# A change to a kernel

A Trainium2 kernel in Tile. Each change is traced through the code before it is run; then its result is given, and at the end why.

## The inputs

From the reference program:

~~~python
D_MODEL = 1024
BATCH = 1
SEQ = 256
DEPTH = 1
D_MIX = D_MODEL
HEAD_DIM = 64
NSA_HEADS = 8
NSA_KV_HEADS = 2
NSA_WIDTH = NSA_HEADS * HEAD_DIM
KV_W = NSA_KV_HEADS * HEAD_DIM
CONV_GROUPS = 8
CONV_WIDTH = D_MIX - NSA_WIDTH
CONV_K = 3
CMP_BLK = 32
CMP_STRIDE = 16
SEL_BLK = 64
SEL_TOPN = 8
WINDOW = 512
Q_BLK = 64
FORCE_SCORE = 1e4
REL_BUCKETS = 32
REL_MAX_DIST = 128
PEER_HEADS = 8
PEER_NKEYS = 128
PEER_EXPERTS = PEER_NKEYS * PEER_NKEYS
PEER_QDIM = 128
PEER_TOPK = 16
PEER_CHUNK = 128
EPS = 1e-6
IN_SIZES = (NSA_WIDTH, KV_W, KV_W, KV_W, KV_W, KV_W, KV_W, NSA_HEADS * 3,
            CONV_WIDTH, CONV_WIDTH, CONV_WIDTH)
IN_COLS = sum(IN_SIZES)
SPLIT_POINTS = tuple(int(v) for v in np.cumsum(IN_SIZES)[:-1])
kernel_name = 'hybrid_nsa_shortconv_peer'
_drawn_inputs = setup_inputs
def setup_inputs(seed: int = 0) -> dict:
    key = jax.random.key(seed)
    ks = jax.random.split(key, 24)
    L, D, dh = DEPTH, D_MODEL, HEAD_DIM
    def nrm(k, shape, s):
        return jax.random.normal(k, shape, jnp.float32) * s
    def gain(k, shape):
        return 1.0 + 0.05 * jax.random.normal(k, shape, jnp.float32)
    return {
        'x': nrm(ks[0], (BATCH, SEQ, D), 1.0),
        'c': nrm(ks[1], (BATCH, D), 1.0),
        'ln_mix_g': gain(ks[2], (L, D)),
        'ln_ffn_g': gain(ks[3], (L, D)),
        'w_mod': nrm(ks[4], (L, D, 6 * D), 0.5 * D ** -0.5),
        'b_mod': nrm(ks[5], (L, 6 * D), 0.02),
        'w_in': nrm(ks[6], (L, D, IN_COLS), D ** -0.5),
        'cmp_pe_k': nrm(ks[7], (L, CMP_BLK, dh), 0.1),
        'cmp_pe_v': nrm(ks[8], (L, CMP_BLK, dh), 0.1),
        'cmp_wk1': nrm(ks[9], (L, CMP_BLK * dh, dh), (CMP_BLK * dh) ** -0.5),
        'cmp_wk2': nrm(ks[10], (L, dh, dh), dh ** -0.5),
        'cmp_wv1': nrm(ks[11], (L, CMP_BLK * dh, dh), (CMP_BLK * dh) ** -0.5),
        'cmp_wv2': nrm(ks[12], (L, dh, dh), dh ** -0.5),
        'conv_w': nrm(ks[13], (L, CONV_K, 1, CONV_WIDTH), CONV_K ** -0.5),
        'norm_attn_g': gain(ks[14], (L, NSA_WIDTH)),
        'norm_conv_g': gain(ks[15], (L, CONV_WIDTH)),
        'w_out': nrm(ks[16], (L, D_MIX, D), D_MIX ** -0.5),
        'peer_wq': nrm(ks[17], (L, D, PEER_HEADS * PEER_QDIM), D ** -0.5),
        'peer_keys': nrm(ks[18], (L, PEER_HEADS, 2, PEER_NKEYS, PEER_QDIM // 2), (PEER_QDIM // 2) ** -0.5),
        'peer_u': nrm(ks[19], (L, PEER_EXPERTS, D), D ** -0.5),
        'peer_v': nrm(ks[20], (L, PEER_EXPERTS, D), PEER_HEADS ** -0.5),
        'rel_table': nrm(ks[21], (REL_BUCKETS, NSA_HEADS), 0.5),
        'ln_final_g': gain(ks[22], (D,)),
    }
def setup_inputs(seed=0):
    import zlib
    import numpy as np
    out = dict(_drawn_inputs(seed))
    spreads = {}
    factors = {'ln_ffn_g': 4.015,
     'cmp_pe_k': 8.0,
     'cmp_pe_v': 3.886,
     'norm_attn_g': 4.927,
     'norm_conv_g': 4.572}
    for name, (base, spread) in spreads.items():
        noise = np.random.default_rng([zlib.crc32(name.encode()), seed]).standard_normal(out[name].shape)
        drawn = base * np.exp(spread * noise) if base else spread * noise
        out[name] = __import__('jax').numpy.asarray(drawn.astype(out[name].dtype))
    for name, factor in factors.items():
        out[name] = (out[name] * factor).astype(out[name].dtype)
    return out
~~~

## The kernel

This version passes the check below. Parts that the changes do not touch are left out, as marked.

~~~python
import math
from contextlib import ExitStack
from itertools import chain, zip_longest
import numpy as np
import concourse.bass as bass
import concourse.tile as tile
from concourse import mybir
from concourse.masks import make_identity
F32 = mybir.dt.float32
F32R = mybir.dt.float32r
F16 = mybir.dt.float16
I32 = mybir.dt.int32
U32 = mybir.dt.uint32
AF = mybir.ActivationFunctionType
OP = mybir.AluOpType
AX = mybir.AxisListType.X
PSUM = bass.MemoryType.PSUM
DRAM = bass.MemoryType.DRAM
T = 256
D = 1024
KT_ = 8
H = 8
NE = 128
XA = 74
EPS = 1e-6
NEG = -1e30
FREE = 1.3
GSC = 2.0 ** 15
(V_C, V_G1, V_G2, V_SH1, V_SC1, V_SH2, V_SC2) = range(0, 56, 8)
V_GA, V_GC, V_CW = 56, 60, 64
NVEC = 76
def layer(nc, tc, d, dbg=None):
    V, S, G, E, Q = nc.vector, nc.scalar, nc.gpsimd, nc.tensor, nc.sync
    es = ExitStack()
    def pool(name, bufs=1, space=None, stack=es, side=None):
        kw = {"space": space} if space is not None else {}
        if side:
            kw["side"] = side
        return stack.enter_context(tc.tile_pool(name=name, bufs=bufs, **kw))
    def show(name, ap):
        if dbg and name in dbg:
            Q.dma_start(dbg[name], ap)
    def mm(out, lhsT, rhs, start, stop):
        E.matmul(out, lhsT, rhs, start=start, stop=stop)
    es.enter_context(tc.manual_schedule())
# ... lines 46 to 48 left out
    def weights(src, n=D):
        raw = wst.tile([128, n], F32, name="wraw", bufs=4)
        Q.dma_start(raw, src)
        return raw
    def split(raw, name="w", p=wst, bufs=3):
        n = raw.shape[1]
        hi = p.tile([128, n], F32R, name=name + "hi", tag=name + "hi", bufs=bufs)
        lo = p.tile([128, n], F32R, name=name + "lo", bufs=bufs)
        if act_busy[0]:
            act_busy[0] -= 1
            V.tensor_copy(hi, raw)
        else:
            S.copy(hi, raw)
        V.tensor_sub(lo, raw, hi.bitcast(F32))
        return hi, lo
# ... lines 64 to 71 left out
    act_busy = [0]
    def ahead(n=3):
        while order and len(ready) < n:
            src, w = order.pop(0)
            ready.append(split(weights(src, w)))
    def next_weights():
        ahead()
        return ready.pop(0)
# ... lines 80 to 83 left out
    aw = pool("awork", stack=fs)
    ps = pool("psf", space=PSUM, stack=fs)
    vec = const.tile([128, NVEC], F32, name="vec")
    S.dma_start(vec, d["vec"])
    xn = f.tile([128, 2, D], F32, name="x")
    for a in range(2):
        Q.dma_start(xn[:, a], d["x"][a * 128:(a + 1) * 128])
    rel = f.tile([33, H], F32, name="rel")
    V.memset(rel, NEG)
    S.dma_start(rel[:32], d["rel"])
    oneh = f.tile([33, 384], F32, name="oneh")
    S.dma_start(oneh, d["oneh"])
    S.preload_act_table_set("natural_log_exp_and_others")
    ones = const.tile([128, 128], F32, name="ones")
    V.memset(ones, 1.0)
    ident = const.tile([128, 128], F32, name="ident")
    make_identity(nc, ident)
    def rstd_steps(out, sums, n, name, rest=None, p=None):
        w = sums.shape[1]
        t = (p or aw).tile([128, 4, w], F32, name=name, bufs=1)
# ... lines 104 to 116 left out
        yield
    def rstd(*args):
        for _ in rstd_steps(*args):
            pass
    cact = const.tile([128, KT_], F32, name="cact")
    ct = f.tile([128, KT_], F32, name="ct")
    S.activation(ct, vec[:, V_C:V_C + 8], AF.Exp, scale=-1.0)
    V.tensor_scalar(ct, ct, 1.0, None, op0=OP.add)
    V.reciprocal(ct, ct)
    V.tensor_mul(cact, vec[:, V_C:V_C + 8], ct)
    def mod_tile(j, k):
        return d["w_mod"][k * 128:(k + 1) * 128, j * D:(j + 1) * D]
    def gather_mod(acc, w, k):
        if k == 0:
            V.tensor_scalar(acc, w, cact[:, 0:1], None, op0=OP.mult)
        else:
            V.scalar_tensor_tensor(acc, w, cact[:, k:k + 1], acc, op0=OP.mult, op1=OP.add)
    def mod_cols(acc, k0, k1):
        p = ps.tile([128, k1 - k0], F32, name="pj", bufs=2)
        for k in range(k0, k1):
            E.matmul(p[:, k - k0:k - k0 + 1], acc[:, k * 128:(k + 1) * 128], ones[:, 0:1], start=k == k0,
                     stop=k == k1 - 1, skip_group_check=True)
        return p
    def mod_vec(j, acc, vb):
        o = const.tile([128, KT_], F32, name="mod%d" % j)
        V.tensor_add(o, mod_cols(acc, 0, KT_), vec[:, vb:vb + KT_])
        return o
    def row_bias(row, out, queue=Q):
        queue.dma_start(out, bass.AP(tensor=d["rows"].tensor, offset=d["rows"].offset + row * D, ap=[[0, 128], [1, D]]))
    def mod_rows(acc, out, bias, psp, tag):
        for n in range(2):
            p = psp.tile([128, 512], F32, name=tag, bufs=2)
            mm(p, ones, acc[:, n * 512:(n + 1) * 512], True, True)
            V.tensor_add(out[:, n * 512:(n + 1) * 512], p, bias[:, n * 512:(n + 1) * 512])
    def macc():
        return f.tile([128, D], F32, name="macc", bufs=4)
    ms1 = f.tile([128, 2], F32, name="ms1")
    r1 = f.tile([128, 2], F32, name="r1")
    xs = [macc() for a in range(2)]
    for a in range(2):
        S.activation(xs[a], xn[:, a], AF.Square, accum_out=ms1[:, a:a + 1])
    rstd(r1, ms1, D, "rs1")
    xT = f.tile([128, KT_, T], F32, name="xT", tag="xT")
    for a in range(2):
        S.activation(xs[a], xn[:, a], AF.Copy, scale=r1[:, a:a + 1])
    for k in range(0, KT_, 2):
        pt = ps.tile([128, 2, T], F32, name="sc", bufs=2)
        for kk in range(2):
            for a in range(2):
                E.transpose(pt[:, kk, a * 128:(a + 1) * 128], xs[a][:, (k + kk) * 128:(k + kk + 1) * 128], ident)
        S.copy(xT[:, k:k + 2], pt)
    skew = dram.tile([128, 384], F32, name="skew")
    rels = f.tile([33, 16, H], F32, name="rels")
    V.tensor_scalar(rels, rel.unsqueeze(1).to_broadcast([33, 16, H]), -1.0, None, op0=OP.mult)
    p = ps.tile([128, 384], F32, name="sc", bufs=2)
    mm(p, rels.rearrange("p r h -> p (r h)"), oneh, True, True)
    sk = f.tile([128, 384], F32, name="sk")
    S.copy(sk, p)
    S.dma_start(skew, sk)
    Wb = f.tile([128, H, T], F32, name="Wb")
    acc = macc()
    for k in range(KT_):
        gather_mod(acc, weights(mod_tile(1, k)), k)
    A1 = const.tile([128, KT_], F32, name="A1")
    sh1 = const.tile([128, KT_], F32, name="sh1")
    pA = mod_cols(acc, 0, KT_)
    acc = macc()
    for k in range(KT_ - 1):
        gather_mod(acc, weights(mod_tile(0, k)), k)
        if k == 4:
            V.tensor_add(A1, pA, vec[:, V_SC1:V_SC1 + KT_])
            V.scalar_tensor_tensor(A1, A1, 1.0, vec[:, V_G1:V_G1 + 8], op0=OP.add, op1=OP.mult)
    w = weights(mod_tile(0, KT_ - 1))
    for k0, k1 in ((0, 2), (2, KT_)):
        cs = slice(k0 * 128, k1 * 128)
        V.scalar_tensor_tensor(acc[:, cs], w[:, cs], cact[:, KT_ - 1:KT_], acc[:, cs], op0=OP.mult, op1=OP.add)
    ahead(1)
    hT = [hp_.tile([128, KT_, T], F32R, name=n) for n in ("hhi", "hlo")]
    for k0, k1 in ((0, 2), (2, KT_)):
        V.tensor_add(sh1[:, k0:k1], mod_cols(acc, k0, k1), vec[:, V_SH1 + k0:V_SH1 + k1])
        for k in range(k0, k1, 2):
            t = aw.tile([128, 2, T], F32, name="ht", tag="pts", bufs=2)
            for i in range(2):
                S.activation(hT[0][:, k + i], xT[:, k + i], AF.Identity, scale=A1[:, k + i:k + i + 1],
                             bias=sh1[:, k + i:k + i + 1])
            V.tensor_scalar(t[:, 0], xT[:, k], A1[:, k:k + 1], sh1[:, k:k + 1], op0=OP.mult, op1=OP.add)
            S.activation(t[:, 1], xT[:, k + 1], AF.Identity, scale=A1[:, k + 1:k + 2], bias=sh1[:, k + 1:k + 2])
            for i in range(2):
                V.tensor_sub(hT[1][:, k + i], t[:, i], hT[0][:, k + i].bitcast(F32))
    def prod3(out, whi, wlo, k_w, k_h, first, last, n=T, off=0):
        hh, hl = hT[0][:, k_h, off:off + n], hT[1][:, k_h, off:off + n]
        mm(out, whi[:, k_w * 128:(k_w + 1) * 128], hh, first, False)
        mm(out, whi[:, k_w * 128:(k_w + 1) * 128], hl, False, False)
        mm(out, wlo[:, k_w * 128:(k_w + 1) * 128], hh, False, last)
    accs = {j: macc() for j in (2, 3, 4)}
    def side_mods():
        tiles = [(j, k) for j in (2, 3, 4) for k in range(KT_)]
        def load(n):
            if n < len(tiles):
                w = f.tile([128, D], F32, name="mraw", bufs=2)
                (Q if n < 2 else G).dma_start(w, mod_tile(*tiles[n]))
                loaded.append(w)
        loaded = []
        load(0)
        load(1)
        yield
        for n, (j, k) in enumerate(tiles):
            gather_mod(accs[j], loaded.pop(0), k)
            load(n + 2)
            yield
    side = side_mods()
    nside = [-1]
    def more_side(n):
        while nside[0] < n:
            next(side, None)
            nside[0] += 1
    def project():
        whi, wlo = next_weights()
        p = ps.tile([128, T], F32, name="pj", bufs=2)
        for k in range(KT_):
            prod3(p, whi, wlo, k, k, k == 0, k == KT_ - 1)
        return p
    KT = f.tile([128, 528], F32, name="KT")
    vc = f.tile([64, 64], F32, name="vc")
    cw1 = [f.tile([128, 16, 64], F32, name="cw1%d" % s, tag="wohi", bufs=4) for s in range(2)]
    cw2 = f.tile([64, 2, 64], F32, name="cw2")
    Ys = []
    for s in range(2):
        Y = f.tile([128, 4, 144], F32, name="Y%d" % s)
# ... lines 246 to 249 left out
        for g in range(2):
            for a in range(2):
                S.copy(Y[a * 64:(a + 1) * 64, g, 0:128], pv[g * 64:(g + 1) * 64, a])
        Ys.append(Y)
        if s == 0:
            for i in range(2):
                Q.dma_start(cw1[i], d["cw1"][:, i])
            Q.dma_start(cw2, d["cw2"])
    def compress(s):
        hp = ps.tile([64, 4, 2, 16], F32, name="pt", bufs=1)
        for j in range(16):
            ya = Ys[s][:, :, j:j + 128].rearrange("p g (n e) -> p g n e", e=8)[:, :, :, 0]
            mm(hp, cw1[s][:, j, :], ya.unsqueeze(2).to_broadcast([128, 4, 2, 16]), j == 0, j == 15)
        yield
        z = aw.tile([64, 4, 2, 16], F32, name="cz", bufs=2)
        S.copy(z[:, 0:3], hp[:, 0:3])
        t = aw.tile([64, 5, 2, 16], F32, name="cg", bufs=2)
        V.tensor_scalar(t[:, 0], z[:, 0:2, 0], z[:, 2, 0, 0:1], None, op0=OP.add)
        V.tensor_mul(t[:, 1], t[:, 0], t[:, 0])
        V.tensor_scalar(t[:, 1], t[:, 1], 0.044715, 1.0, op0=OP.mult, op1=OP.add)
        V.tensor_mul(t[:, 1], t[:, 1], t[:, 0])
        yield
        S.activation(t[:, 2], t[:, 1], AF.Exp, scale=-2.0 * math.sqrt(2.0 / math.pi))
        V.tensor_scalar(t[:, 2], t[:, 2], 1.0, None, op0=OP.add)
        V.reciprocal(t[:, 3], t[:, 2])
        hid = f.tile([64, 2, 32], F32, name="hid%d" % s)
        G.memset(hid, 0.0)
        V.tensor_mul(hid[:, :, 0:15], t[:, 0, :, 0:15], t[:, 3, :, 0:15])
        yield
        p = ps.tile([128, 128], F32, name="pt", bufs=1)
        if s == 0:
            for g in range(2):
                mm(p[g * 64:(g + 1) * 64, 0:16], cw2[:, 0], hid[:, g, 0:16], True, True)
            S.copy(KT[:, 0:16], p[:, 0:16])
        else:
            mm(p[0:64, 0:64], hid, cw2[:, 1], True, True)
            S.copy(vc, p[0:64, 0:64])
        yield
    qT = f.tile([128, 4, T], F32, name="qT")
    def query(c):
        p = project()
        yield
        S.activation(qT[:, c], p, AF.Copy, scale=-0.125)
        yield
    def keys(i):
        p = project()
        yield
        S.copy(KT[:, i:i + T], p)
        yield
    def run(*gens):
        for _ in zip_longest(*gens):
            pass
    com = [compress(s) for s in range(2)]
    more_side(0)
    for i, steps in enumerate((query(0), query(1), query(2), query(3), keys(16), keys(272))):
        next(steps)
        if i < 4:
            next(com[0])
        if i == 1:
            for j in range(0, 128, 16):
                Q.dma_start(Wb[j:j + 16], bass.AP(tensor=skew.tensor, offset=skew.offset + 127 - j,
                                                  ap=[[384 * H - 1, 16], [384, H], [1, T]]))
        next(steps)
        if i >= 3:
            next(com[1])
        more_side(i + 1)
    Pc = [f.tile([128, 2, 32], F32, name="Pc%d" % i) for i in range(2)]
    for t in Pc:
        G.memset(t, 0.0)
    gate = f.tile([128, 2, 24], F32, name="gate")
    vg = f.tile([128, 2, 256], F32, name="vg")
    class Unit:
        def __init__(self, c, qt):
            self.c, self.qt = c, qt
            self.nk, self.ncm = 128 * (qt + 1), 15 if qt else 7
            self.heads, self.PT = [], []
        def scores(self, g):
            c, nk = self.c, self.nk
            gs = slice(g * 64, (g + 1) * 64)
            sc = ps.tile([128, 2, 512], F32, name="sc", bufs=2)
            qa = qT[gs, c, self.qt * 128:(self.qt + 1) * 128]
            mm(sc[:, 0, 0:16 + nk], qa, KT[gs, 0:16 + nk], True, True)
            mm(sc[:, 1, 16:16 + nk], qa, KT[gs, 272:272 + nk], True, True)
            Sb = aw.tile([128, 2, T], F32, name="Sb", bufs=3)
            Sc = aw.tile([128, 16], F32, name="Sc", bufs=4)
            m = aw.tile([128, 3, 3], F32, name="sm", bufs=4)
            self.heads.append((sc, Sb, Sc, m))
        def exps(self, g):
            nk, ncm, h = self.nk, self.ncm, g * 4 + self.c
            sc, Sb, Sc, m = self.heads[g]
            k0 = 31 if self.qt else 159
            for b in range(2):
                V.tensor_tensor_reduce(Sb[:, b, :nk], sc[:, b, 16:16 + nk], Wb[:, h, T - nk:], 1.0, -NEG,
                                       OP.add, OP.min, m[:, 0, b + 1:b + 2])
            V.tensor_tensor_reduce(Sc[:, :ncm], sc[:, 0, :ncm], Wb[:, h, k0:k0 + 16 * (ncm - 1) + 1:16], 1.0, -NEG,
                                   OP.add, OP.min, m[:, 0, 0:1])
            for b in range(2):
                S.activation(Sb[:, b, :nk], Sb[:, b, :nk], AF.Exp, scale=-1.0, bias=m[:, 0, b + 1:b + 2],
                             accum_out=m[:, 1, b + 1:b + 2])
            S.activation(Sc[:, :ncm], Sc[:, :ncm], AF.Exp, scale=-1.0, bias=m[:, 0, 0:1], accum_out=m[:, 1, 0:1])
        def weigh(self):
            nk, ncm = self.nk, self.ncm
            for g in range(2):
                h = g * 4 + self.c
                sc, Sb, Sc, m = self.heads[g]
                V.reciprocal(m[:, 2], m[:, 1])
                V.tensor_mul(m[:, 2], m[:, 2], gate[:, self.qt, h * 3:h * 3 + 3])
                V.tensor_scalar(Pc[self.qt][:, g, :ncm], Sc[:, :ncm], m[:, 2, 0:1], None, op0=OP.mult)
                for b in range(2):
                    V.tensor_scalar(Sb[:, b, :nk], Sb[:, b, :nk], m[:, 2, b + 1:b + 2], None, op0=OP.mult)
        def turn(self, g):
            qt, Sb = self.qt, self.heads[g][1]
            pt = ps.tile([128, 2, qt + 1, 128], F32, name="pt", bufs=1)
            for b in range(2):
                for kt in range(qt + 1):
                    E.transpose(pt[:, b, kt], Sb[:, b, kt * 128:(kt + 1) * 128], ident)
            pts = aw.tile([128, 2, qt + 1, 128], F32, name="pts", bufs=2)
            S.copy(pts, pt)
            self.PT.append(pts)
        def turn_compressed(self):
            pct = ps.tile([64, 128], F32, name="pt", bufs=1)
            E.transpose(pct, Pc[self.qt].rearrange("p g n -> p (g n)"), ident)
            self.pcs = aw.tile([64, 128], F32, name="pcs", bufs=2)
            S.copy(self.pcs, pct)
        def values(self, oT):
            qt, ncm = self.qt, self.ncm
            for g in range(2):
                o = oT[g * 64:(g + 1) * 64, qt * 128:(qt + 1) * 128]
                mm(o, vc[g * 32:g * 32 + ncm], self.pcs[g * 32:g * 32 + ncm], True, False)
                for b in range(2):
                    for kt in range(qt + 1):
                        mm(o, vg[:, kt, b * 128 + g * 64:b * 128 + (g + 1) * 64], self.PT[g][:, b, kt], False,
                           b == 1 and kt == qt)
    units = [Unit(c, qt) for c in range(4) for qt in range(2)]
    for g in range(2):
        units[0].scores(g)
    pv = [ps.tile([128, 280], F32, name="pj", bufs=2) for a in range(2)]
    for k in range(0, KT_, 2):
        whi, wlo = next_weights()
        if k == 2:
            for g in range(2):
                units[0].exps(g)
        if k == 4:
            next(com[1])
        if k in (0, 4):
            more_side(nside[0] + 1)
        for kk in range(2):
            for a in range(2):
                hh, hl = (hT[i][:, k + kk, a * 128:(a + 1) * 128] for i in range(2))
                wh, wl = (w[:, kk * 280:(kk + 1) * 280] for w in (whi, wlo))
                mm(pv[a], hh, wh, k + kk == 0, False)
                mm(pv[a], hh, wl, False, False)
                mm(pv[a], hl, wh, False, k + kk == KT_ - 1)
    for a in range(2):
        S.activation(gate[:, a], pv[a][:, 256:280], AF.Exp, scale=-1.0)
        S.copy(vg[:, a], pv[a][:, :256])
    V.tensor_scalar(gate, gate, 1.0, None, op0=OP.add)
    V.reciprocal(gate, gate)
    rowi = f.tile([128, 1], F32, name="rowi")
    G.iota(rowi, pattern=[[0, 1]], base=0, channel_multiplier=1, allow_small_or_imprecise_dtypes=True)
    V.tensor_scalar(rowi, rowi, 31.0, None, op0=OP.is_ge)
    V.tensor_scalar(gate[:, 0, 0:24:3], gate[:, 0, 0:24:3], rowi, None, op0=OP.mult)
    mc = [f.tile([128, 4, T], F32R, name="mchi"), f.tile([128, 4, T], F32R, name="mclo")]
    sums = [f.tile([128, T], F32, name="sumc"), f.tile([128, T], F32, name="suma")]
    def square(i, c, src):
        if c == 0:
            S.activation(sums[i], src, AF.Square)
        else:
            t = aw.tile([128, T], F32, name="sq", bufs=2)
            S.activation(t, src, AF.Square)
            V.tensor_add(sums[i], sums[i], t)
    def group_rstd(i, name):
        p = ps.tile([128, 2], F32, name="pj", bufs=2)
        for a in range(2):
            mm(p[:, a:a + 1], sums[i][:, a * 128:(a + 1) * 128], ones[:, 0:1], True, True)
        r = f.tile([128, 2], F32, name=name)
        rstd(r, p, 512, name + "t")
        return r
    def out_weights(k):
        return split(weights(d["w_out"][k]), "wo", f, 4)
    def out_products(m, w, a, c0, c1):
        p = ps.tile([128, c1 - c0], F32, name="pj", bufs=2)
        ts = slice(a * 128, (a + 1) * 128)
        for k in range(4):
            mm(p, m[0][:, k, ts], w[k][0][:, c0:c1], k == 0, False)
            mm(p, m[0][:, k, ts], w[k][1][:, c0:c1], False, False)
            mm(p, m[1][:, k, ts], w[k][0][:, c0:c1], False, k == 3)
        return p
    gt1 = f.tile([128, D], F32, name="gt1")
    def add_out(p, r, a, c0, c1):
        t = aw.tile([128, c1 - c0], F32, name="cot", bufs=2)
        V.scalar_tensor_tensor(t, p, r[:, a:a + 1], gt1[:, c0:c1], op0=OP.mult, op1=OP.mult)
        V.tensor_add(xn[:, a, c0:c1], xn[:, a, c0:c1], t)
    def conv():
        bias = aw.tile([128, D], F32, name="mbias", tag="junk", bufs=1)
        row_bias(0, bias)
        w = []
        zs = [aw.tile([128, 2 + T], F32, name="cvz%d" % i) for i in range(2)]
        for z in zs:
            V.memset(z[:, 0:2], 0.0)
        for c in range(4):
            p = project()
            yield
            chs = aw.tile([128, T], F32, name="chs", bufs=2)
            S.copy(chs, p)
            if c > 1:
                w.append(out_weights(2 + 2 * (c - 2) + 2))
            yield
            p = project()
            yield
            z = zs[c % 2]
            V.tensor_mul(z[:, 2:], p, chs)
            y = aw.tile([128, T], F32, name="cvy", bufs=2)
            cw = lambda i: vec[:, V_CW + i * 4 + c:V_CW + i * 4 + c + 1]
            V.tensor_scalar(y, z[:, 2:], cw(2), None, op0=OP.mult)
            V.scalar_tensor_tensor(y, z[:, 1:1 + T], cw(1), y, op0=OP.mult, op1=OP.add)
            V.scalar_tensor_tensor(y, z[:, 0:T], cw(0), y, op0=OP.mult, op1=OP.add)
            if c > 1:
                w.append(out_weights(2 + 2 * (c - 2) + 3))
            yield
            p = project()
            yield
            oc = aw.tile([128, T], F32, name="oc", bufs=1)
            V.tensor_mul(oc, p, y)
            square(0, c, oc)
            gc = vec[:, V_GC + c:V_GC + c + 1]
            S.activation(mc[0][:, c], oc, AF.Copy, scale=gc)
            V.scalar_tensor_tensor(mc[1][:, c], oc, gc, mc[0][:, c].bitcast(F32), op0=OP.mult, op1=OP.subtract)
            if c == 3:
                more_side(8)
                mod_rows(accs[2], gt1, bias, ps, "pj")
                rc = group_rstd(0, "rc")
            yield
        for a in range(2):
            for n in range(2):
                p = out_products(mc, w, a, n * 512, n * 512 + 512)
                yield
                add_out(p, rc, a, n * 512, n * 512 + 512)
                yield
    mah = f.tile([128, 2, 4, T], F32R, name="mah", tag="xT")
    ma = [mah[:, 0], mah[:, 1]]
    fill = conv()
    for u, unit in enumerate(units):
        c, qt = unit.c, unit.qt
        if qt == 0:
            oT = ps.tile([128, T], F32, name="oT", bufs=1)
        if u == 0:
            unit.weigh()
            next(fill)
        after = units[u + 1] if u + 1 < len(units) else None
        for g in range(2):
            unit.turn(g)
            if after:
                after.scores(g)
        unit.turn_compressed()
        if after:
            for g in range(2):
                after.exps(g)
        next(fill, None)
        if after:
            after.weigh()
        next(fill, None)
        more_side(nside[0] + 1)
        unit.values(oT)
        next(fill, None)
        if qt:
            square(1, c, oT)
            ga = vec[:, V_GA + c:V_GA + c + 1]
            S.activation(ma[0][:, c], oT, AF.Copy, scale=ga)
            V.scalar_tensor_tensor(ma[1][:, c], oT, ga, ma[0][:, c].bitcast(F32), op0=OP.mult, op1=OP.subtract)
        next(fill, None)
        more_side(nside[0] + 1)
    for _ in fill:
        pass
    more_side(24)
    ahead()
    w = [ready.pop(0) for _ in range(3)] + [out_weights(3)]
    sh2 = mod_vec(3, accs[3], V_SH2)
    A2 = mod_vec(4, accs[4], V_SC2)
    V.scalar_tensor_tensor(A2, A2, 1.0, vec[:, V_G2:V_G2 + 8], op0=OP.add, op1=OP.mult)
    ra = group_rstd(1, "ra")
    ms2 = f.tile([128, 2, 8], F32, name="ms2")
    def attn_out(p, a, i, c0, c1):
        add_out(p, ra, a, c0, c1)
        j = aw.tile([128, 512], F32, name="j2", tag="junk", bufs=1)
        S.activation(j[:, :c1 - c0], xn[:, a, c0:c1], AF.Square, accum_out=ms2[:, a, i:i + 1])
    def gather_squares(a, i):
        V.tensor_scalar(ms2[:, a, 4 + i:5 + i], ms2[:, a, i:i + 1], 1.0 / D, ms2[:, a, 3 + i:4 + i] if i else EPS,
                        op0=OP.mult, op1=OP.add)
    def diagonal(a, i):
        rstd(ms2[:, a, 7:8], ms2[:, a, i:i + 1], D, "rs2%d" % a, ms2[:, a, 3 + i:4 + i])
        dg = aw.tile([128, 128], F32, name="dg", bufs=2)
        V.tensor_scalar(dg, ident, ms2[:, a, 7:8], None, op0=OP.mult)
        return dg
    def norm_turned(a, dg):
        out = []
        for k in range(0, KT_, 4):
            p = ps.tile([128, 4, 128], F32, name="sc", bufs=2)
            for kk in range(4):
                mm(p[:, kk], xn[:, a, (k + kk) * 128:(k + kk + 1) * 128], dg, True, True)
            out.append(p)
        return out
    def modulate2(a, pts):
        ts = slice(a * 128, (a + 1) * 128)
        t = aw.tile([128, KT_, 128], F32, name="ht2", bufs=1)
        for k in range(4):
            V.tensor_scalar(t[:, k], pts[0][:, k], A2[:, k:k + 1], sh2[:, k:k + 1], op0=OP.mult, op1=OP.add)
            S.copy(hT[0][:, k, ts], t[:, k])
            V.tensor_sub(hT[1][:, k, ts], t[:, k], hT[0][:, k, ts].bitcast(F32))
            yield
        for k in range(4, 8):
            S.activation(t[:, k], pts[1][:, k - 4], AF.Identity, scale=A2[:, k:k + 1], bias=sh2[:, k:k + 1])
            S.copy(hT[0][:, k, ts], t[:, k])
            V.tensor_sub(hT[1][:, k, ts], t[:, k], hT[0][:, k, ts].bitcast(F32))
            yield
    p0 = out_products(ma, w, 0, 0, 512)
    p1 = out_products(ma, w, 0, 512, 1024)
    attn_out(p0, 0, 0, 0, 512)
    gather_squares(0, 0)
    p2 = out_products(ma, w, 1, 0, 512)
    attn_out(p1, 0, 1, 512, 1024)
    dg = diagonal(0, 1)
    p3 = out_products(ma, w, 1, 512, 768)
    attn_out(p2, 1, 0, 0, 512)
    gather_squares(1, 0)
    pts = norm_turned(0, dg)
    p4 = out_products(ma, w, 1, 768, 1024)
    attn_out(p3, 1, 1, 512, 768)
    gather_squares(1, 1)
    mod = modulate2(0, pts)
    for _ in range(4):
        next(mod)
    attn_out(p4, 1, 2, 768, 1024)
    dg = diagonal(1, 2)
    run(mod)
    run(modulate2(1, norm_turned(1, dg)))
    x1d = dram.tile([128, 2, D], F32, name="x1d")
    G.dma_start(x1d, xn)
# ... lines 588 to 591 left out
    i1T = gp.tile([128, T], F16, name="i1T")
    i2T = gp.tile([128, T], F16, name="i2T")
    gT = [gp.tile([128, T], F16, name="gThi"), gp.tile([128, T], F16, name="gTlo")]
    iot = gp.tile([128, 128, 4], F16, name="iot")
    Ba = pool("Ba").tile([128, T // 4, XA, 4], F32, name="Ba")
    ps = pool("psg", space=PSUM)
    tk = ExitStack()
    k = pool("topk", stack=tk)
    kps = pool("pstk", space=PSUM, stack=tk)
    iof = k.tile([128, 128, 4], F32, name="iof")
    G.iota(iof, pattern=[[1, 128], [0, 4]], base=0, channel_multiplier=0, allow_small_or_imprecise_dtypes=True)
    V.tensor_copy(iot, iof)
    io50 = k.tile([128, 50], F32, name="io50")
    G.iota(io50, pattern=[[1, 50]], base=0, channel_multiplier=0, allow_small_or_imprecise_dtypes=True)
    pk = k.tile([128, H, 128], F32, name="pk")
    G.dma_start(pk, d["pk"])
    sco = k.tile([128, 2, H, 2, 128], F32, name="sco")
    def queries():
        def score(q, h):
            p = [kps.tile([128, 2, 128], F32, name="pk", bufs=2) for s in range(2)]
            for a in range(2):
                for s in range(2):
                    half = slice(s * 64, (s + 1) * 64)
                    mm(p[s][:, a], q[half, a * 128:(a + 1) * 128], pk[half, h], True, True)
            for s in range(2):
                S.copy(sco[:, :, h, s], p[s])
        q = None
        for h in range(H):
            whi, wlo = next_weights()
            p = kps.tile([128, T], F32, name="pq", bufs=2)
# ... lines 622 to 625 left out
            q = k.tile([128, T], F32, name="pqs", bufs=2)
            S.copy(q, p)
            yield
        yield
        score(q, H - 1)
    def topk():
        v = k.tile([128, 16, 2, 16], F32, name="tv")
        ix = k.tile([128, 16, 2, 16], U32, name="tix")
        lo8, hi8 = slice(0, 8), slice(8, 16)
        def top16(v, ix, srcs, n):
            ms = [k.tile([128, n], F32, name="tm%d_%d" % (n, i), bufs=2) for i in range(len(srcs))]
# ... lines 637 to 654 left out
        ixf = k.tile([128, 16, 2, 16], F32, name="ixf")
# ... lines 656 to 658 left out
        cand = k.tile([128, 16, 50], F32, name="cand")
        cid = k.tile([128, 16, 50], F32, name="cid")
        for t, o in ((v, cand), (ixf, cid)):
            at = 0
            for a in range(5):
                n = 16 // (a + 1)
                V.tensor_tensor(o[:, :, at:at + n], t[:, :, 0, a:a + 1].to_broadcast([128, 16, n]),
                                t[:, :, 1, 0:n], op=OP.add)
                at += n
            V.tensor_tensor(o[:, :, at:at + 6].rearrange("p t (a b) -> p t a b", b=2),
                            t[:, :, 0, 5:8].unsqueeze(3).to_broadcast([128, 16, 3, 2]),
                            t[:, :, 1, 0:2].unsqueeze(2).to_broadcast([128, 16, 3, 2]), op=OP.add)
            at += 6
            V.tensor_tensor(o[:, :, at:at + 8], t[:, :, 0, 8:16], t[:, :, 1, 0:1].to_broadcast([128, 16, 8]),
                            op=OP.add)
            yield 1.10
        tv = k.tile([128, 16, 16], F32, name="t16")
        tp = k.tile([128, 16, 16], U32, name="tp")
# ... lines 677 to 680 left out
        w = k.tile([128, 16, 16], F32, name="w16")
        V.tensor_tensor(w, tv, tv[:, :, 0:1].to_broadcast([128, 16, 16]), op=OP.subtract)
        yield 0.35
        S.activation(w, w, AF.Exp)
        act_busy[0] = 1
        yield 1.20
        den = k.tile([128, 2, 16], F32, name="den")
# ... lines 688 to 690 left out
        tpf = k.tile([128, 16, 16], F32, name="tpf")
        V.tensor_copy(tpf, tp)
        yield 0.00
        eid = k.tile([128, 16, 16], F32, name="eid")
        for th in range(16):
            e = k.tile([128, 16, 50], F32, name="eq", bufs=2)
# ... lines 697 to 704 left out
        ei = k.tile([128, 3, T], I32, name="ei")
        for a in range(2):
            ts = slice(a * 128, (a + 1) * 128)
            p = kps.tile([128, 2, 128], F32, name="pk", bufs=2)
# ... lines 709 to 711 left out
            ws = k.tile([128, 128], F32, name="ws", bufs=2)
# ... lines 713 to 720 left out
    def gelu_tile(B, j):
        whi, wlo = next_weights()
        p = ps.tile([128, T], F32, name="ps", bufs=2)
        for kk in range(KT_):
            prod3(p, whi, wlo, kk, kk, kk == 0, kk == KT_ - 1)
        S.activation(B[:, :, j, :], p.rearrange("p (b t) -> p b t", t=4), AF.Gelu_apprx_tanh)
    def last_gate():
        acc = k.tile([128, D], F32, name="gacc")
        for j in range(KT_):
            gather_mod(acc, weights(mod_tile(5, j)), j)
            yield 1.2
        bias = k.tile([128, D], F32, name="gbias")
        row_bias(1, bias, G)
        yield 0.0
        mod_rows(acc, bias, bias, kps, "pq")
        V.tensor_scalar(bias, bias, 1.0 / GSC, None, op0=OP.mult)
        G.dma_start(gt2d, bias)
        yield 0.6
    gt2d = dram.tile([128, D], F32, name="gt2d")
# ... lines 740 to 759 left out
    Bb = pool("Bb").tile([128, T // 4, NE - XA, 4], F32, name="Bb")
    ap = pool("apool")
    ops = pool("psout", space=PSUM)
    acc = [[ops.tile([128, 512], F32, name="acc%d%d" % (a, n)) for n in range(2)] for a in range(2)]
# ... lines 764 to 766 left out
    class Gate:
        def __init__(self, B, e0, n):
            self.B, self.e0, self.n = B, e0, n
            self.tb, self.hot, self.sums = 0, None, None
        def onehots(self):
# ... lines 772 to 775 left out
            o2 = oh.tile([128, 2, 128, 4], F16, name="o2", bufs=2)
            V.tensor_tensor(o2, iot.unsqueeze(1).to_broadcast([128, 2, 128, 4]),
                            b4(i2T[:, ts]).to_broadcast([128, 2, 128, 4]), op=OP.is_equal)
            o1 = oh.tile([128, 2, n, 4], F16, name="o1", bufs=1)
# ... lines 780 to 782 left out
            for s in range(2):
                t = oh.tile([128, 2, n, 4], F16, name="gw%d" % s, bufs=2)
# ... lines 785 to 788 left out
        def products(self):
            if self.hot is None:
                return
            tb, o2, gw = self.hot
            ps_ = []
            for a in range(2):
                p = gps.tile([128, 4, 128], F32, name="pg", bufs=2)
                for b in range(4):
                    mm(p[:, b, :self.n], o2[:, a, :, b], gw[0][:, a, :, b], True, False)
                    mm(p[:, b, :self.n], o2[:, a, :, b], gw[1][:, a, :, b], False, True)
                ps_.append(p)
            self.hot, self.sums = None, (tb, ps_)
        def multiply(self):
            if self.sums is None:
                return
            tb, ps_ = self.sums
            for a in range(2):
                Bv = self.B[:, tb * 2 + a].rearrange("p e t -> p t e")
                V.tensor_tensor(Bv, ps_[a][:, :, :self.n], Bv, op=OP.mult)
            self.sums = None
        def finish(self):
            while self.hot or self.sums or self.tb < T // 8:
                self.multiply()
                self.products()
                self.onehots()
    def split_acts(i):
# ... lines 815 to 817 left out
        src = B[:, :, j:j + 2, :].rearrange("p b e t -> p e b t")
        ah = ap.tile([128, 2, T], F32R, name="ah", bufs=2)
        al = ap.tile([128, 2, T], F32R, name="al", bufs=2)
# ... lines 821 to 826 left out
    def out_tile(i, acts, w, a, ns=(0, 1)):
        (ah, al), (vh, vl) = acts, w
        ts = slice(a * 128, (a + 1) * 128)
        for l, r, st, sp in ((ah, vh, True, False), (ah, vl, False, False), (al, vh, False, True)):
            for n in ns:
                mm(acc[a][n], l[:, i % 2, ts], r[:, n * 512:(n + 1) * 512], st and i == 0, sp and i == NE - 1)
    gate = Gate(Ba, 0, XA)
# ... lines 834 to 845 left out
    gate = Gate(Bb, XA, NE - XA)
    gate.onehots()
    for i in range(0, NE - 2, 2):
# ... lines 849 to 862 left out
        if i == XA - 4:
# ... lines 864 to 866 left out
            x1 = fin.tile([128, 2, D], F32, name="x1")
            g2 = fin.tile([128, D], F32, name="g2")
            lnf = fin.tile([128, D], F32, name="lnf")
# ... lines 870 to 875 left out
    for tiles, a, n in ((last[:2], 0, 0), (last[:2], 0, 1), (last[2:], 0, 0), (last[2:], 0, 1), (last, 1, 0), (last, 1, 1)):
        for i, t, wt in tiles:
            out_tile(i, t, wt, a, (n,))
    ms = fin.tile([128, 2, 8], F32, name="ms")
    y = fin.tile([128, 2, D], F32, name="y")
    def residual(a, n, c0=0, c1=512):
        cs = slice(n * 512 + c0, n * 512 + c1)
        t = fin.tile([128, c1 - c0], F32, name="ft%d" % c0)
        V.tensor_mul(t, acc[a][n][:, c0:c1], g2[:, cs])
        yield
        V.tensor_add(x1[:, a, cs], x1[:, a, cs], t)
        yield
    def squares(a, i, c0, c1, out):
        S.activation(out[:, :c1 - c0], x1[:, a, c0:c1], AF.Square, accum_out=ms[:, a, i:i + 1])
    def gather(a, i):
        V.tensor_scalar(ms[:, a, 4 + i:5 + i], ms[:, a, i:i + 1], 1.0 / D, ms[:, a, 3 + i:4 + i] if i else EPS,
                        op0=OP.mult, op1=OP.add)
    def norm(a, i):
        return rstd_steps(ms[:, a, 7:8], ms[:, a, i:i + 1], D, "rs3%d" % a, ms[:, a, 3 + i:4 + i], fin)
    def store(a, eng, c0, c1):
        eng.dma_start(d["out"][a * 128:(a + 1) * 128, c0:c1], y[:, a, c0:c1])
# ... lines 897 to 909 left out
    ra, rb = residual(1, 1, 0, 256), residual(1, 1, 256, 512)
# ... lines 911 to 935 left out
def _onehot():
    dist = 255 - np.arange(384)
    n = np.maximum(dist, 0)
    ratio = np.log(np.maximum(n, 1).astype(np.float32) / np.float32(16)) / np.float32(math.log(128 / 16))
    large = 16 + (ratio.astype(np.float32) * np.float32(16)).astype(np.int32)
    bucket = np.where(n < 16, n, np.minimum(large, 31))
    o = np.zeros((33, 384), np.float32)
    o[np.where(dist >= 0, bucket, 32), np.arange(384)] = 1.0
    return o
def _tiles(w):
    n = w.shape[1] // 128
    return w.reshape(8, 128, n, 128).transpose(2, 1, 0, 3)
# ... lines 948 to 958 left out
    vec = np.concatenate([col(np.asarray(c)[0]), col(ln_mix_g[0]), col(ln_ffn_g[0]), col(bm[0]), col(bm[1]),
                          col(bm[3]), col(bm[4]), col(np.asarray(norm_attn_g)[0][perm]), col(norm_conv_g[0])]
                         + [col(np.asarray(conv_w)[0, i, 0]) for i in range(3)], axis=1)
# ... lines 962 to 976 left out
def kernel(**inputs):
# ... lines 978 to 982 left out
    for name, a in arrays.items():
        d[name] = nc.dram_tensor(name, a.shape, mybir.dt.from_np(a.dtype), kind="ExternalInput").ap()
    d["out"] = nc.dram_tensor("out", (T, D), F32, kind="ExternalOutput").ap()
# ... lines 986 to 990 left out
~~~

## The check

Each version is built for the chip and then run in the instruction-level simulator with its race detector on. The run must end, and the outputs must be finite and agree with the reference within bounds. A version can fail by a data race, a semaphore race, a deadlock, NaN or inf, wrong values, a read of memory that it has not written, or a refusal by the build. The simulator fills memory that was never written with NaN and refuses most reads of bytes that still belong to an earlier tile. Tile gives a tile its slot at its first write; tiles of one tag take their slots in the order in which the code first writes them, while other ready work may be reordered; a deadlock over slots is found when the kernel is built.

## Change 1, to the kernel above

~~~diff
--- before.py
+++ after.py
@@ -221,7 +221,12 @@
         load(1)
         yield
         for n, (j, k) in enumerate(tiles):
-            gather_mod(accs[j], loaded.pop(0), k)
+            w = loaded.pop(0)
+            if n < 8 or k == 0:
+                gather_mod(accs[j], w, k)
+            else:
+                S.activation(w, w, AF.Copy, scale=cact[:, k:k + 1])
+                G.tensor_add(accs[j], accs[j], w)
             load(n + 2)
             yield
     side = side_mods()
@@ -330,33 +335,23 @@
             qa = qT[gs, c, self.qt * 128:(self.qt + 1) * 128]
             mm(sc[:, 0, 0:16 + nk], qa, KT[gs, 0:16 + nk], True, True)
             mm(sc[:, 1, 16:16 + nk], qa, KT[gs, 272:272 + nk], True, True)
-            Sb = aw.tile([128, 2, T], F32, name="Sb", bufs=3)
-            Sc = aw.tile([128, 16], F32, name="Sc", bufs=4)
-            m = aw.tile([128, 3, 3], F32, name="sm", bufs=4)
-            self.heads.append((sc, Sb, Sc, m))
+            if g == 0:
+                self.m = aw.tile([128, 3, 2, 3], F32, name="sm", bufs=3)
+            self.heads.append((sc, aw.tile([128, 2, T], F32, name="Sb", bufs=3)))
         def exps(self, g):
             nk, ncm, h = self.nk, self.ncm, g * 4 + self.c
-            sc, Sb, Sc, m = self.heads[g]
+            (sc, Sb), m, pc = self.heads[g], self.m, Pc[self.qt]
             k0 = 31 if self.qt else 159
             for b in range(2):
                 V.tensor_tensor_reduce(Sb[:, b, :nk], sc[:, b, 16:16 + nk], Wb[:, h, T - nk:], 1.0, -NEG,
-                                       OP.add, OP.min, m[:, 0, b + 1:b + 2])
-            V.tensor_tensor_reduce(Sc[:, :ncm], sc[:, 0, :ncm], Wb[:, h, k0:k0 + 16 * (ncm - 1) + 1:16], 1.0, -NEG,
-                                   OP.add, OP.min, m[:, 0, 0:1])
+                                       OP.add, OP.min, m[:, 0, g, b + 1:b + 2])
+            V.tensor_tensor_reduce(pc[:, g, :ncm], sc[:, 0, :ncm], Wb[:, h, k0:k0 + 16 * (ncm - 1) + 1:16], 1.0, -NEG,
+                                   OP.add, OP.min, m[:, 0, g, 0:1])
             for b in range(2):
-                S.activation(Sb[:, b, :nk], Sb[:, b, :nk], AF.Exp, scale=-1.0, bias=m[:, 0, b + 1:b + 2],
-                             accum_out=m[:, 1, b + 1:b + 2])
-            S.activation(Sc[:, :ncm], Sc[:, :ncm], AF.Exp, scale=-1.0, bias=m[:, 0, 0:1], accum_out=m[:, 1, 0:1])
-        def weigh(self):
-            nk, ncm = self.nk, self.ncm
-            for g in range(2):
-                h = g * 4 + self.c
-                sc, Sb, Sc, m = self.heads[g]
-                V.reciprocal(m[:, 2], m[:, 1])
-                V.tensor_mul(m[:, 2], m[:, 2], gate[:, self.qt, h * 3:h * 3 + 3])
-                V.tensor_scalar(Pc[self.qt][:, g, :ncm], Sc[:, :ncm], m[:, 2, 0:1], None, op0=OP.mult)
-                for b in range(2):
-                    V.tensor_scalar(Sb[:, b, :nk], Sb[:, b, :nk], m[:, 2, b + 1:b + 2], None, op0=OP.mult)
+                S.activation(Sb[:, b, :nk], Sb[:, b, :nk], AF.Exp, scale=-1.0, bias=m[:, 0, g, b + 1:b + 2],
+                             accum_out=m[:, 1, g, b + 1:b + 2])
+            S.activation(pc[:, g, :ncm], pc[:, g, :ncm], AF.Exp, scale=-1.0, bias=m[:, 0, g, 0:1],
+                         accum_out=m[:, 1, g, 0:1])
         def turn(self, g):
             qt, Sb = self.qt, self.heads[g][1]
             pt = ps.tile([128, 2, qt + 1, 128], F32, name="pt", bufs=1)
@@ -371,15 +366,31 @@
             E.transpose(pct, Pc[self.qt].rearrange("p g n -> p (g n)"), ident)
             self.pcs = aw.tile([64, 128], F32, name="pcs", bufs=2)
             S.copy(self.pcs, pct)
-        def values(self, oT):
+        def values(self):
             qt, ncm = self.qt, self.ncm
+            self.ob = ps.tile([128, 2, 3, 64], F32, name="pt", bufs=1)
             for g in range(2):
-                o = oT[g * 64:(g + 1) * 64, qt * 128:(qt + 1) * 128]
-                mm(o, vc[g * 32:g * 32 + ncm], self.pcs[g * 32:g * 32 + ncm], True, False)
+                mm(self.ob[:, g, 0], self.pcs[g * 32:g * 32 + ncm], vc[g * 32:g * 32 + ncm], True, True)
                 for b in range(2):
                     for kt in range(qt + 1):
-                        mm(o, vg[:, kt, b * 128 + g * 64:b * 128 + (g + 1) * 64], self.PT[g][:, b, kt], False,
-                           b == 1 and kt == qt)
+                        mm(self.ob[:, g, 1 + b], self.PT[g][:, b, kt], vg[:, kt, b * 128 + g * 64:b * 128 + (g + 1) * 64],
+                           kt == 0, kt == qt)
+        def combine(self):
+            m, qt, c = self.m, self.qt, self.c
+            V.reciprocal(m[:, 2], m[:, 1])
+            gs = gate[:, qt].rearrange("p (g c b) -> p g c b", g=2, c=4)[:, :, c]
+            V.tensor_mul(m[:, 2], m[:, 2], gs)
+            self.o = aw.tile([128, 2, 64], F32, name="oq", bufs=2)
+            for g in range(2):
+                V.tensor_scalar(self.o[:, g], self.ob[:, g, 0], m[:, 2, g, 0:1], None, op0=OP.mult)
+                for b in (1, 2):
+                    V.scalar_tensor_tensor(self.o[:, g], self.ob[:, g, b], m[:, 2, g, b:b + 1], self.o[:, g],
+                                           op0=OP.mult, op1=OP.add)
+            j = aw.tile([128, 128], F32, name="oj", bufs=1)
+            S.activation(j, self.o.rearrange("p g d -> p (g d)"), AF.Square, accum_out=sqa[:, qt, c:c + 1])
+        def turn_out(self, oT):
+            E.transpose(oT[:, self.qt * 128:(self.qt + 1) * 128], self.o.rearrange("p g d -> p (g d)"), ident)
+    sqa = f.tile([128, 2, 4], F32, name="sqa")
     units = [Unit(c, qt) for c in range(4) for qt in range(2)]
     for g in range(2):
         units[0].scores(g)
@@ -410,21 +421,14 @@
     V.tensor_scalar(rowi, rowi, 31.0, None, op0=OP.is_ge)
     V.tensor_scalar(gate[:, 0, 0:24:3], gate[:, 0, 0:24:3], rowi, None, op0=OP.mult)
     mc = [f.tile([128, 4, T], F32R, name="mchi"), f.tile([128, 4, T], F32R, name="mclo")]
-    sums = [f.tile([128, T], F32, name="sumc"), f.tile([128, T], F32, name="suma")]
-    def square(i, c, src):
+    sums = f.tile([128, T], F32, name="sums")
+    def square(c, src):
         if c == 0:
-            S.activation(sums[i], src, AF.Square)
+            S.activation(sums, src, AF.Square)
         else:
             t = aw.tile([128, T], F32, name="sq", bufs=2)
             S.activation(t, src, AF.Square)
-            V.tensor_add(sums[i], sums[i], t)
-    def group_rstd(i, name):
-        p = ps.tile([128, 2], F32, name="pj", bufs=2)
-        for a in range(2):
-            mm(p[:, a:a + 1], sums[i][:, a * 128:(a + 1) * 128], ones[:, 0:1], True, True)
-        r = f.tile([128, 2], F32, name=name)
-        rstd(r, p, 512, name + "t")
-        return r
+            V.tensor_add(sums, sums, t)
     def out_weights(k):
         return split(weights(d["w_out"][k]), "wo", f, 4)
     def out_products(m, w, a, c0, c1):
@@ -471,14 +475,18 @@
             yield
             oc = aw.tile([128, T], F32, name="oc", bufs=1)
             V.tensor_mul(oc, p, y)
-            square(0, c, oc)
+            square(c, oc)
             gc = vec[:, V_GC + c:V_GC + c + 1]
             S.activation(mc[0][:, c], oc, AF.Copy, scale=gc)
             V.scalar_tensor_tensor(mc[1][:, c], oc, gc, mc[0][:, c].bitcast(F32), op0=OP.mult, op1=OP.subtract)
             if c == 3:
                 more_side(8)
                 mod_rows(accs[2], gt1, bias, ps, "pj")
-                rc = group_rstd(0, "rc")
+                p = ps.tile([128, 2], F32, name="pj", bufs=2)
+                for a in range(2):
+                    mm(p[:, a:a + 1], sums[:, a * 128:(a + 1) * 128], ones[:, 0:1], True, True)
+                rc = f.tile([128, 2], F32, name="rc")
+                rstd(rc, p, 512, "rct")
             yield
         for a in range(2):
             for n in range(2):
@@ -489,45 +497,51 @@
     mah = f.tile([128, 2, 4, T], F32R, name="mah", tag="xT")
     ma = [mah[:, 0], mah[:, 1]]
     fill = conv()
+    oT = None
+    def finish(unit):
+        nonlocal oT
+        c = unit.c
+        if unit.qt == 0:
+            oT = ps.tile([128, T], F32, name="oT", bufs=1)
+        unit.turn_out(oT)
+        if unit.qt:
+            ga = vec[:, V_GA + c:V_GA + c + 1]
+            S.activation(ma[0][:, c], oT, AF.Copy, scale=ga)
+            V.scalar_tensor_tensor(ma[1][:, c], oT, ga, ma[0][:, c].bitcast(F32), op0=OP.mult, op1=OP.subtract)
+    next(fill)
     for u, unit in enumerate(units):
-        c, qt = unit.c, unit.qt
-        if qt == 0:
-            oT = ps.tile([128, T], F32, name="oT", bufs=1)
-        if u == 0:
-            unit.weigh()
-            next(fill)
         after = units[u + 1] if u + 1 < len(units) else None
         for g in range(2):
             unit.turn(g)
             if after:
                 after.scores(g)
         unit.turn_compressed()
+        if u:
+            finish(units[u - 1])
         if after:
             for g in range(2):
                 after.exps(g)
         next(fill, None)
-        if after:
-            after.weigh()
         next(fill, None)
         more_side(nside[0] + 1)
-        unit.values(oT)
+        unit.values()
+        unit.combine()
         next(fill, None)
-        if qt:
-            square(1, c, oT)
-            ga = vec[:, V_GA + c:V_GA + c + 1]
-            S.activation(ma[0][:, c], oT, AF.Copy, scale=ga)
-            V.scalar_tensor_tensor(ma[1][:, c], oT, ga, ma[0][:, c].bitcast(F32), op0=OP.mult, op1=OP.subtract)
         next(fill, None)
         more_side(nside[0] + 1)
     for _ in fill:
         pass
+    finish(units[-1])
     more_side(24)
     ahead()
     w = [ready.pop(0) for _ in range(3)] + [out_weights(3)]
     sh2 = mod_vec(3, accs[3], V_SH2)
     A2 = mod_vec(4, accs[4], V_SC2)
     V.scalar_tensor_tensor(A2, A2, 1.0, vec[:, V_G2:V_G2 + 8], op0=OP.add, op1=OP.mult)
-    ra = group_rstd(1, "ra")
+    ra = f.tile([128, 2], F32, name="ra")
+    t = f.tile([128, 2], F32, name="sqt")
+    V.tensor_reduce(t, sqa, axis=AX, op=OP.add)
+    rstd(ra, t, 512, "rat")
     ms2 = f.tile([128, 2, 8], F32, name="ms2")
     def attn_out(p, a, i, c0, c1):
         add_out(p, ra, a, c0, c1)
@@ -581,6 +595,7 @@
         next(mod)
     attn_out(p4, 1, 2, 768, 1024)
     dg = diagonal(1, 2)
+    ahead()
     run(mod)
     run(modulate2(1, norm_turned(1, dg)))
     x1d = dram.tile([128, 2, D], F32, name="x1d")
~~~

### Trace

1. The diff, hunk by hunk.
- `side_mods`: for n ≥ 8 and k > 0, ScalarE scales `w` (tag `mraw`, 2 slots) in place and GpSimd adds it into `accs[j]`.
- `scores`: `m` becomes one [128,3,2,3] tile per unit (`sm`, 3 slots); `Sc` goes.
- `exps`: compressed scores go straight into `Pc[qt]`; `weigh` goes.
- `values`: writes a new PSUM tile `ob` [128,2,3,64] under tag `pt`, operands swapped; new `combine`, `turn_out`, `sqa`, tags `oq`, `oj`.
- `sums`/`square`: one tile; `group_rstd` inlined for `rc`.
- Main loop: `finish` of the previous unit, `oT` allocated there.
- `ra` from `sqa`; one more `ahead()`.

2. `side_mods`. n=0..7 take the old path. n=8 (j=3, k=0) and n=16 (j=4, k=0) take `gather_mod`, which writes the whole of `accs[j]` first. n=9 to 15 and 17 to 23 compute `w*cact[:,k]` and add it: the same sum. All operands of `G.tensor_add` are float32 in SBUF, so GpSimd touches no PSUM. `load(n + 2)` on GpSimd follows the add that last reads that slot in program order, and the scale it depends on needs only an earlier load. No cycle forms.

3. `m` and `Sb` slots. `self.m` is written in `exps` (rows 0 and 1, both g, all three columns) and last read in `combine`. In trip u, `after.exps` writes m(u+1) while m(u) waits for `combine`: two live of three. `V.reciprocal(m[:, 2], m[:, 1])` reads six written values. `Sb` of unit u is last read by `turn(g)`, which precedes `after.exps`; the four tiles cycle through three slots with each reader earlier in program order.

4. `Pc` reuse. Is it overwritten before it is read? Units alternate qt. `units[0].exps` writes `Pc[0]`; trip 0 reads it in `turn_compressed`, then writes `Pc[1]`; trip 1 reads `Pc[1]`, then writes `Pc[0]`. Trip 7 reads `Pc[1]` written in trip 6. Columns from `ncm` up stay at the memset zero. For rows under 31 at qt=0, the minimum subtraction gives exp(0)=1 at the extreme entry, so the sum is at least 1 and the reciprocal finite; `rowi` has zeroed that gate.

5. Arithmetic and layout. `mm(ob[:, g, 0], pcs[rows], vc[rows])`: stationary [ncm,128], moving [ncm,64], output 128 queries × 64. The branch products take `PT` [128 keys,128 queries] and `vg` [128 keys,64]. `gs` splits 24 as g·12 + c·3 + b, equal to (g·4+c)·3+b. The transpose of `o` "(g d)" gives partition g·64+d, the old `oT` layout. `sqa[:, qt, c]` sums 128 squares per query; four c give 512, and `ra[:, a]` is indexed by token in partitions as `add_out` needs. All eight entries of `sqa` are written before the reduce. The values agree with the old form.

6. Written-bits in `ob`. The tile is 2·3·64·4 = 1536 bytes, one bank. Six groups share it, each opened with start. The Trainium skill ("PSUM — Partial Sum Buffer") states that a first matmul clears bits, not data, over the bank, and harms only a group still open. At qt=1 the order is (g,0) closed at once, then b=0 kt=0,1, then b=1 kt=0,1: each group closes before the next opens. Finished sums keep their data.

7. Slot `pt` and `oT`. Order per trip: `pt`(g=0), `pt`(g=1), `pct`, `ob`; each is read by ScalarE or VectorE before the next is written. `ob` needs `pct` released by `S.copy(self.pcs, pct)`, which it needs anyway. The next `pt` waits on `combine`, which depends on nothing later. `oT`: trip 1 allocates and writes columns 0:128, trip 2 writes 128:256 and reads all, trip 3 allocates anew; `finish(units[-1])` closes c=3. `oq` of unit u is read in trip u+1 before that trip's `combine`. Banks: `pj` 2, `sc` 4, `pt` 1, `oT` 1, eight as before. SBUF loses `suma` (1 KiB) and `Sc`, gains about 1.6 KiB; the total cannot be formed.

8. Row tiles writing `ob`. Do two TensorE writes from different row tiles now reach the same bank and quadrants? In the old `values`, g=0 wrote partitions 0:64 and g=1 partitions 64:128 of `oT`. Now every matmul writes all 128 partitions of one bank. The TensorE sequence at u=0:
- M1: `pcs[0:7]`, `vc[0:7]`, rows from partition 0, at most 32 rows.
- M2, M3: 128-row products for g=0.
- M4: `pcs[32:39]`, `vc[32:39]`, rows from partition 32.
- M5, M6: 128-row products for g=1.
At qt=1 the small ones have 15 rows and four full products lie between. The Trainium skill ("TensorE: Matmul & The Clock Gate") states that the operand's start partition picks the row tile, so M1 is tile row 0 and M4 tile row 32. The PSUM page quotes the rule that different row tiles may not access one bank together and that software must synchronise them, since two such writes collide. Between M1 and M4 the code places no wait, and Tile gives two TensorE instructions queue order only, which does not suffice across row tiles. The columns differ (0:64 against 192:256), and disjoint columns do not avoid a collision.

9. Does anything close step 8? M2 and M3 occupy all array rows, and matmuls start and end in program order, so on the chip M1 has very probably drained before M4 begins. That goes through unrelated instructions, not a semaphore. How a tiled write is ordered against a full-array write into the same bank, the Trainium skill does not say. The kernel keeps such writes apart elsewhere: `score` gives the two 64-row halves separate tiles `p[s]`. In `scores` the two g halves likewise take separate `sc` tiles. In old `values` the quadrants were disjoint. The new `ob` is the only place where two row tiles share bank and quadrants, and no line orders them.

10. Fill timing and `ahead()`. `next(fill)` once, then four per trip, the same count as before, so `next_weights` pops in the same sequence. The added `ahead()` splits up to three tiles into the three `whi`/`wlo` slots after `out_products` p4, the last reader of `w[0:3]`. `order` and `ready` are defined in lines left out; the printed part keeps pop order.

11. Weighing. Values, slots, written-bits and first writes all close. The open item is step 8: M1 and M4, row tiles 0 and 32, write one PSUM bank on all four quadrants with nothing but queue order, in each of the eight units. The intervening full-row matmuls may count as ordering, which leaves a real chance of a pass. The forecast is a PSUM bank conflict at the first `values()`.

Verdict before the run: it fails with a data race (chance of passing: 42 in 100).

### Result

The version failed with a data race.

~~~text
PsumBankConflict: PSUM bank conflict (core 0): PE WRITE(pt_877) and the earlier PE WRITE(pt_877) both use PSUM bank 6, partitions 0-31, and nothing orders them: the earlier instruction is PE instruction #370 and engine PE is only synchronized with PE instructions through #345. PSUM collision: two Tensor Engine matmuls from different row tiles (stationary operands at SBUF partitions 0 and 32, tiling mode 32x128) write the same PSUM bank quadrant (partitions 0-127 and 0-127) without ordering. The PE array runs different row tiles of one tiling mode concurrently; on trn2 this is NRT error 1004 (PSUM_COLLISION) at 4 or more fp32 columns per matmul and silently wrong sums at 1-2 columns.
Prior Instruction I-878 :  PE Matmult wait:S[Activation_49]>=72 out=[dt.float32@pt_877_set:[[384, 128], [1, 64]]] in=[dt.float32@vc_267_set:[[64, 7], [1, 64]], dt.float32@pcs_827_set:[[128, 7], [1, 128]]] start_tensor_calc=True stop_tensor_calc=True tile_size=(32, 128) tile_position=(0, 0) 
Current Instruction I-881 :  PE Matmult out=[dt.float32@pt_877_set+192:[[384, 128], [1, 64]]] in=[dt.float32@vc_267_set+2048:[[64, 7], [1, 64]], dt.float32@pcs_827_set+4096:[[128, 7], [1, 128]]] start_tensor_calc=True stop_tensor_calc=True tile_size=(32, 128) tile_position=(32, 0) 
~~~

## Trying a fix

Step 8 found it: I-878 is M1, row tile 0, and I-881 is M4, row tile 32, both on all partitions of `pt_877` in bank 6 with nothing ordering them. A repair must start both stationary operands at one partition; a zero-padded `vc` does that without another bank.

~~~diff
--- before.py
+++ after.py
@@ -243,5 +243,6 @@
         return p
     KT = f.tile([128, 528], F32, name="KT")
-    vc = f.tile([64, 64], F32, name="vc")
+    vc = f.tile([64, 2, 64], F32, name="vc")
+    G.memset(vc, 0.0)
     cw1 = [f.tile([128, 16, 64], F32, name="cw1%d" % s, tag="wohi", bufs=4) for s in range(2)]
     cw2 = f.tile([64, 2, 64], F32, name="cw2")
@@ -289,5 +290,6 @@
         else:
             mm(p[0:64, 0:64], hid, cw2[:, 1], True, True)
-            S.copy(vc, p[0:64, 0:64])
+            for g in range(2):
+                S.copy(vc[g * 32:(g + 1) * 32, g], p[g * 32:(g + 1) * 32, 0:64])
         yield
     qT = f.tile([128, 4, T], F32, name="qT")
@@ -368,8 +370,8 @@
             S.copy(self.pcs, pct)
         def values(self):
-            qt, ncm = self.qt, self.ncm
+            qt = self.qt
             self.ob = ps.tile([128, 2, 3, 64], F32, name="pt", bufs=1)
             for g in range(2):
-                mm(self.ob[:, g, 0], self.pcs[g * 32:g * 32 + ncm], vc[g * 32:g * 32 + ncm], True, True)
+                mm(self.ob[:, g, 0], self.pcs, vc[:, g], True, True)
                 for b in range(2):
                     for kt in range(qt + 1):
~~~

Both compressed products now take `pcs` rows 0 to 63 from partition 0, so they share one row tile and queue order is enough. `vc[:, g]` is zero on the other group's rows, and the unused columns of `Pc` are zero, so the sums stay the same. `vc` grows by 256 bytes per partition, a small risk to the SBUF total. A later fault hidden by this one, in `combine` or `finish`, is the larger risk. Chance of passing: 80 in 100.

The patched version passed the check.

The pass confirms that the conflict is gone, that `vc` fits and that the sums agree, in the simulator only, since no chip ran it. It cures the fault and keeps the change. The cause's "must start both stationary operands at one partition" is too strong: separate banks or a wait would also serve. The forecast's feared later fault in `combine` or `finish` did not appear. No other printed place needs mending.

## Why change 1 failed

The rule is in the Trainium skill ("PSUM — Partial Sum Buffer"): different row tiles must not access one bank at the same time, and software must synchronise them. The earlier kernel had the same row tiles, protected by outputs `oT[g * 64:(g + 1) * 64]` in disjoint quadrants.

On a chip such a collision raises error 1004 at 64 columns; whether the full-array matmuls keep this pair apart there was not run.

The trace in hindsight. Step 8 decided it and holds. The result settles the doubt of steps 9 and 11: the checker does not accept the full-row matmuls between the pair as ordering. Step 9's "very probably drained" was a guess about chip timing and stays not run. Step 10 rested on left-out lines for `order` and `ready`. The patched version keeps the code of steps 2 to 4 and 10, and the slots of step 7, so those closures hold in the simulator. No second fault was named.

To carry over. When a change swaps matmul operands or moves outputs so that several products share a PSUM tile, list each matmul's operand start partition and output quadrants. Two row tiles of one tiling mode writing one bank and quadrant need separate banks or quadrants, a wait or an explicit drain, or operands that start at one partition, zero-padded where needed; disjoint columns are not enough.
